# A change to a kernel

A Trainium2 kernel in raw Bass. Each change is traced through the code before it is run; then its result is given, and at the end why.

## The inputs

From the reference program:

~~~python
D_MODEL = 1024
BATCH = 1
SEQ = 512
DEPTH = 1
DEC_BATCH = 8
DEC_SEQ = 1
PAST_LEN = 4096
PAGE_SIZE = 128
F32 = jnp.float32
NORM_EPS = 1e-6
A_HEADS = 6
A_HEAD_DIM = 64
A_WIDTH = A_HEADS * A_HEAD_DIM
DILATED_GROUPS = ((128, 1), (512, 4), (2048, 16))
DIL_KEYS = 128
SWA_SPAN = 2048
B_HEADS = 4
B_HEAD_DIM = 64
B_WIDTH = B_HEADS * B_HEAD_DIM
SB_BLOCK = 128
SB_BIAS_INIT = -6.0
C_HEADS = 4
C_KEY_DIM = 64
C_VAL_DIM = 64
C_KEY_WIDTH = C_HEADS * C_KEY_DIM
C_VAL_WIDTH = C_HEADS * C_VAL_DIM
HGRN_CHUNK = 64
D_GROUPS = 4
D_GROUP_DIM = 64
D_WIDTH = D_GROUPS * D_GROUP_DIM
SGU_CHUNK = 128
N_BRANCH = 4
PROJ_SPLITS = (A_WIDTH, A_WIDTH, A_WIDTH, B_WIDTH, B_WIDTH, B_WIDTH, C_KEY_WIDTH, C_KEY_WIDTH, C_VAL_WIDTH, C_VAL_WIDTH, D_WIDTH, D_WIDTH)
IN_WIDTH = sum(PROJ_SPLITS)
N_EXPERTS = 64
TOP_K = 8
N_EXPERT_GROUPS = 8
TOPK_GROUPS = 4
EXPERT_DIM = 256
SHARED_DIM = 256
ROUTE_SCALE = 2.5
MOE_BLOCK = 128
~~~

The reference program's inputs, by name, type and shape:

~~~text
x_prompt: float32 [1, 512, 1024]
x_sample: float32 [8, 1, 1024]
c_prompt: float32 [1, 1024]
c_sample: float32 [8, 1024]
cache_swa_k: float32 [1, 8, 2048, 6, 64]
cache_swa_v: float32 [1, 8, 2048, 6, 64]
cache_sb_k: float32 [1, 320, 128, 4, 64]
cache_sb_v: float32 [1, 320, 128, 4, 64]
state_hgrn: float32 [1, 8, 4, 64, 64]
page_table: int32 [8, 32]
norm1_g: float32 [1, 1024]
norm2_g: float32 [1, 1024]
w_ada: float32 [1, 1024, 6144]
b_ada: float32 [1, 6144]
w_in: float32 [1, 1024, 3456]
a_q_norm_g: float32 [1, 64]
a_k_norm_g: float32 [1, 64]
sb_bias: float32 [1, 4]
c_lower_bounds: float32 [1, 256]
c_out_norm_g: float32 [1, 64]
sgu_w: float32 [1, 4, 128, 128]
sgu_b: float32 [1, 4, 128]
w_branch_a: float32 [1, 384, 1024]
w_branch_b: float32 [1, 256, 1024]
w_branch_c: float32 [1, 256, 1024]
w_branch_d: float32 [1, 256, 1024]
w_merge_gate: float32 [1, 1024, 4096]
b_merge_gate: float32 [1, 4096]
w_out: float32 [1, 1024, 1024]
w_router: float32 [1, 1024, 64]
b_router: float32 [1, 64]
w_exp_gate: float32 [1, 64, 1024, 256]
w_exp_up: float32 [1, 64, 1024, 256]
w_exp_down: float32 [1, 64, 256, 1024]
w_sh_gate: float32 [1, 1024, 256]
w_sh_up: float32 [1, 1024, 256]
w_sh_down: float32 [1, 256, 1024]
~~~

## The kernel

This version passes the check below. Parts that the changes do not touch are left out, as marked.

~~~python
from contextlib import ExitStack
import concourse.bass as bass
from concourse import mybir
ALU = mybir.AluOpType
ACT = mybir.ActivationFunctionType
F32 = mybir.dt.float32
I32 = mybir.dt.int32
U32 = mybir.dt.uint32
AX = mybir.AxisListType.X
P = 128
D = 1024
KC = D // P
SEQ = 512
NT = SEQ // P
NS = 8
TILES = NT + 1
TOK = SEQ + NS
AH, BH, CH, DG, HD = 6, 4, 4, 4, 64
AW, BW = AH * HD, BH * HD
# ... lines 20 to 24 left out
NE, TOPK, EG, TOPG = 64, 8, 8, 4
ED = 256
SUB = 64
LANES = 6
MAXP = 22
# ... lines 30 to 34 left out
NB = 4
# ... lines 36 to 39 left out
BR_K = [AW // P, BW // P, 2, 2]
BR_AT = [0, 3, 5, 7]
# ... lines 42 to 48 stand in the diff
idx_ready        bs_ov
 c_x c_ab c_e c_q c_k c_lev c_cp  c_kt c_ktc c_pv c_s c_raw c_sum c_sqrt hg_out
s0_in c_vd c_new
d_gelu d_o oT_ps oT_evac m_sig m_acc x2_in sh_out0 sh_out1 x1_out g_ps mod_b x1_ready
sh_gu sh_sg sh_h sh_hT sh_hTc sh_y sh_row
r_log r_sc r_mask r_pos r_tab_in r_tab r_ready
# ... lines 55 to 58 left out
        self.eng, self.sem, self.n = eng, sem, 0
# ... lines 60 to 67 left out
LAST_MIN = -(-TOK * TOPK // SUB) // LANES
# ... lines 69 to 80 left out
GATE_WINDOW, GATE_C = 44, 52
FILL = [("gate", u) for u in range(GATE_C)]
# ... lines 83 to 95 left out
def trunk(nc, A, O):
# ... lines 97 to 101 left out
    gated = nc.dram_tensor("gate_logits", (32, P, TOK), F32, kind="Internal").ap()
    modd = nc.dram_tensor("late_modulation", (9, 4 * D), F32, kind="Internal").ap()
    shared = nc.dram_tensor("shared_rows", (TOK, D), F32, kind="Internal").ap()
    x1d = nc.dram_tensor("x1_rows", (TOK, D), F32, kind="Internal").ap()
    yd = nc.dram_tensor("expert_rows", (TOK * TOPK, D), F32, kind="Internal").ap()
    with ExitStack() as ctx:
        sem = {n: ctx.enter_context(nc.semaphore(n)) for n in SEMS}
# ... lines 109 to 111 left out
        def view(off, dims, parts=P, dt=F32):
            n = 1
            for d in dims:
                n *= d
            ap = arena[0:parts, off:off + n]
            if dt is not F32:
                ap = ap.bitcast(dt)
            names = "abcd"[:len(dims)]
            if len(dims) > 1:
                kw = {names[i]: dims[i] for i in range(1, len(dims))}
                ap = ap.rearrange(f"p ({' '.join(names)}) -> p {' '.join(names)}", **kw)
            return ap
# ... lines 124 to 133 left out
        bank = [ctx.enter_context(nc.psum_tensor(f"bank{i}", [P, 512], F32)) for i in range(8)]
        ident, ones, tri_gt, tri_lt = new([P]), new([P]), new([P]), new([P])
# ... lines 136 to 149 left out
        HT = region(KC * TOK)
        hT = view(HT, [KC, TOK])
        MOD = region(3 * D)
        mod_sb = view(MOD, [3, D])
        ring = region(8192)
        X = region(5760)
        W = region(TILES * 1792)
        PV = region(TILES * 1664)
        T = region(14 * SEQ)
# ... lines 159 to 162 left out
        BS_Z = region(3 * AW)
        bs_z = view(BS_Z, [NS, 32, BH])
        xr = view(X, [TILES, D])
# ... lines 166 to 173 left out
        LATE_HALVES = [6, 5, 5]
# ... lines 175 to 234 left out
        c_S = view(W + 8192, [2, HD])
        c_tot = view(W + 8320, [2, NT])
# ... lines 237 to 245 stand in the diff
        HALF = TOK // 2
        row_half = [slice(0, HALF), slice(HALF, TOK)]
        oT = view(T, [9, TOK])
# ... lines 249 to 258 stand in the diff
        junk2 = view(PV + 7168, [D])
        sh_act = [view(T + 1024 + 512 * i, [ED]) for i in range(2)]
        shared_mid = [view(T + 1280 + 512 * i, [ED]) for i in range(2)]
        shared_midT = [view(T + 2048 + 256 * i, [2, P]) for i in range(2)]
        xg = [view(at, [D]) for at in (PV + 7168, RS, BS_Z)]
        xT = [view(HT + 4096 + 1024 * i, [KC, P]) for i in range(3)]
# ... lines 265 to 268 left out
        TAB = AM + NT * P
        last_p = view(TAB + 294, [1], 1, dt=I32)
        ORD = WR
        orders = view(ORD, [MAXB + 6, 6], dt=I32)
# ... lines 273 to 301 left out
        f_sem = [[("gp0", 128), ("gp1", 128), ("w_late", 80), ("x2_in", 32)],
# ... lines 303 to 312 left out
        def rows(t):
            return P if t < NT else NS
# ... lines 315 to 318 left out
        def _(sp):
            def load(dst, src, s):
                sp.dma_start(dst, src).then_inc(sem[s], 16)
            def w_panel(name, c0, w):
                return A[name][0, :, c0:c0 + w].rearrange("(c p) n -> p c n", p=P)
            def panel_load(kind, g):
                i = at_of[(kind, g)]
                half = panels[i][2]
                s = f"w_in{half}"
                if same_half[i]:
                    before, g0, _ = panels[same_half[i][-1]]
                    sp.wait_ge(sem["dense_out"], used_at[before](g0))
                dst = panel[half]
                if kind == "in":
                    w = min(PANEL, IN_W - g * PANEL)
                    load(dst[:, :, 0:w], w_panel("w_in", g * PANEL, w), s)
                elif kind == "out":
                    if g == 0:
                        sp.wait_ge(sem["fl_ps"], len(FILL))
                    else:
                        sp.wait_ge(sem["br_ps"], 24)
                    load(dst, w_panel("w_out", g * PANEL, PANEL), s)
            def gate_load(q):
                br, half, c0 = q // 2 % NB, q // 8, q % 2 * 2 * P
                if q == 1:
                    sp.wait_ge(sem["dense_out"], LATE_OUT)
                if q >= 2:
                    sp.wait_ge(sem["fl_ps"], gate_used(q - 2))
                load(gate_place(q), w_panel("w_merge_gate", br * D + half * PANEL + c0, 2 * P), f"gp{q % 2}")
            def late_load(n):
                if n == 0:
                    sp.wait_ge(sem["kvv_used"], 32 + NS)
                if n >= 3:
                    sp.wait_ge(sem["fl_ps"], FILL_AT[("ada", 4 + (n - 3) // 2)] + 1)
                g, r0 = 4 + n // 2, n % 2 * 4 * P
                load(late_half[n % 3], A["w_ada"][0, r0:r0 + 4 * P, g * PANEL:(g + 1) * PANEL].rearrange("(c p) n -> p c n", p=P), f"gl_in{n % 3}")
            def branch_load(k):
                half, br = k // NB, k % NB
                if k == 0:
                    sp.wait_ge(sem["fl_ps"], FILL_AT[("ada", 11)] + 1)
                if k >= 4:
                    sp.wait_ge(sem["br_ps"], 4 * (k - 4) + 4)
# ... lines 361 to 369 stand in the diff
                src = A["w_ada"][0, n % 2 * 4 * P:(n % 2 + 1) * 4 * P, n // 2 * PANEL:(n // 2 + 1) * PANEL]
                load(ada_half[n], src.rearrange("(c p) n -> p c n", p=P), ADA_SEM[n // 2])
            load(cs[0:NS, :], A["c_sample"], "c_in")
            load(cs[NS:NS + 1, :], A["c_prompt"], "c_in")
            load(xr[:, 0:NT, :], A["x_prompt"][0].rearrange("(t p) d -> p t d", p=P), "x_in")
            load(xr[0:NS, NT, :], A["x_sample"][:, 0, :], "x_in")
# ... lines 376 to 382 left out
            sp.wait_ge(sem["qk_norm"], TILES)
            sp.wait_ge(sem["dense_evac"], IN0_OUT + 5 * TILES)
            for n, (name, buf, c) in enumerate((("swa_k", pqk, AW), ("swa_v", pv, 0), ("sb_k", pqk, 2 * AW + BW), ("sb_v", pv, AW))):
                w = AW if n < 2 else BW
                sp.dma_start(O[name + "_p"].rearrange("(t p) n -> p t n", p=P), buf[:, 0:NT, c:c + w]).then_inc(sem["rows_out"], 16)
                sp.dma_start(O[name + "_s"], buf[0:NS, NT, c:c + w]).then_inc(sem["rows_out"], 16)
# ... lines 389 to 418 left out
            for two in range(2):
                load(c_S0[two * HD:two * HD + HD, :, :, :], A["state_hgrn"][0].rearrange("b (c two) k v -> two k b c v", two=2)[two], "s0_in")
            for n in range(3, 16):
                late_load(n)
                if n == 11:
# ... lines 424 to 429 stand in the diff
            sp.wait_ge(sem["c_new"], 2)
            for two in range(2):
                for c in range(2):
                    load(O["hgrn_s"].rearrange("b (c two) k v -> c two k b v", two=2)[c, two], c_new[two * HD:two * HD + HD, :, c, :], "s0_in")
# ... lines 434 to 448 stand in the diff
            sp.wait_ge(sem["rows_out"], 16 * 9)
            branch_load(2)
# ... lines 451 to 467 stand in the diff
            sp.wait_ge(sem["m_acc"], 32)
            load(w_shared_dn, w_panel("w_sh_down", 0, D), "w_late")
            for i, t in enumerate(ROW_ORDER):
                sp.wait_ge(sem["h_row"], TILES + i + 1)
                sp.dma_start(h2d[t * P:t * P + rows(t), :], hrow[i % 2][0:rows(t), :]).then_inc(sem[f"hro{i % 2}"], 16)
# ... lines 473 to 479 stand in the diff
            load(x1f[:, 0:NT, :], x1d[0:SEQ, :].rearrange("(t p) d -> p t d", p=P), "bada_in")
            load(x1f[0:NS, NT, :], x1d[SEQ:TOK, :], "bada_in")
            load(acc[NT][0:NS, :], shared[SEQ:TOK, :], "bada_in")
            sp.wait_ge(sem["gu_done"], last * 3 + 3)
            for t in range(NT):
                load(acc[t], shared[t * P:t * P + P, :], "bada_in")
            for q in range(3):
                sp.wait_ge(sem[f"yst{q}"], last * 16 + 16)
            for n in range(TILES * TOPK // 2):
# ... lines 489 to 495 left out
                load(fbuf[u % 2][kk][0:rows(t), :, :], yd.rearrange("(n k) d -> n k d", k=TOPK)[t * P:t * P + rows(t), 2 * kk:2 * kk + 2, :], f_sem[u % 2][kk][0])
            sp.wait_ge(sem["rows_out"], 16 * 9)
            sp.wait_ge(sem["hg_out"], 16 * 4)
            sp.wait_ge(sem["s0_in"], 16 * 6)
# ... lines 500 to 503 left out
        def _(pool):
# ... lines 505 to 544 left out
            for n in range(64):
# ... lines 546 to 555 left out
                elif n == 34:
                    pool.wait_ge(sem["t_ps"], 17)
                    pool.wait_ge(sem["bs_dve"], 4)
                    pool.wait_ge(sem["rows_out"], 16 * 8)
# ... lines 560 to 576 left out
            w_rows = [A[name][0].rearrange("e (p c) n -> (e p) (c n)", p=P) for name in ("w_exp_gate", "w_exp_up", "w_exp_down")]
            def weight_rows(dst, src, index, s):
                pool.indirect_dma_start(out=dst, out_offset=None, in_=src, bounds_check=NE * P - 1, oob_is_err=False,
                                        in_offset=bass.IndirectOffsetOnAxis(ap=index, axis=0)).then_inc(sem[s], 16)
            def load_gate_up(q, at, lanes=range(2)):
# ... lines 582 to 589 stand in the diff
                                        in_offset=bass.IndirectOffsetOnAxis(ap=at[:, 0:1], axis=0)).then_inc(sem[f"gather{q}"], 16)
            def block_scatter(q, at):
                pool.indirect_dma_start(out=yd, out_offset=bass.IndirectOffsetOnAxis(ap=at[:, 5:6], axis=0), in_=ybuf[q],
                                        in_offset=None, bounds_check=TOK * TOPK - 1, oob_is_err=False).then_inc(sem[f"yst{q}"], 16)
# ... lines 594 to 614 left out
            row = [orders[:, n, :] for n in range(8)]
            pool.wait_ge(sem["r_ready"], 1)
            last = pool.value_load(last_p, min_val=LAST_MIN - 1, max_val=MAXP - 2) + 1
            load_gate_up(0, row[1])
            load_down(0, row[2])
            pool.wait_ge(sem["x1_out"], 16 * (TILES + 2))
# ... lines 621 to 637 stand in the diff
            block_gather(1, row[4])
            pool.wait_ge(sem["gu_done"], 1)
            load_gate_up(0, row[4])
            pool.wait_ge(sem["x_t"], 3)
            block_gather(2, row[5])
# ... lines 643 to 673 left out
        def _(act):
            step = Chain(act, sem["act_chain"])
            fn = nc.scalar.activation
            def norm_stats(t, out):
                n = rows(t)
                step(fn(out[0:n], xr[0:n, t, :], ACT.Square, accum_out=ssq[0:n, t:t + 1]))
                fn(rstd[0:n, t:t + 1], ssq[0:n, t:t + 1], ACT.Sqrt, bias=eps_t[0:n], scale=1.0 / D).then_inc(sem["rstd_sqrt"], 1)
            def hT_copies(i, t, b):
                n = rows(t)
                for j in range(2):
                    act.wait_ge(sem["h_ps"], 2 * i + j + 1)
                    src = bank[b + j][:, 0:4 * n].rearrange("p (c n) -> p c n", n=n)
                    act.copy(hT[:, 4 * j:4 * j + 4, cols(t)], src).then_inc(sem["hT_evac"], 1)
# ... lines 687 to 696 left out
            for g in range(4):
                act.wait_ge(sem["dense_out"], g + 1)
                act.copy(mod_rows[:, g, :], bank[ADA_BANK[g]][:, 0:P]).then_inc(sem["dense_evac"], 1)
# ... lines 700 to 718 left out
            def columns(t):
                for j in range(4):
                    act.wait_ge(sem["t_ps"], 4 * t + j + 1)
                    w = 4 if j < 3 else 2
                    src = bank[2 + j][:, 0:P * w].rearrange("p (c n) -> p c n", n=P)
                    act.copy(tt[:, 4 * j:4 * j + w, cols(t)], src).then_inc(sem["t_evac"], 1)
            for i in range(7):
                for u in range(TILES):
                    rows_in(i, u)
                    if (i, u) == (5, 1):
# ... lines 729 to 731 left out
                        fn(bs_l, bs_l, ACT.Ln, bias=ones[:, 0:1]).then_inc(sem["bs_act"], 1)
                    if (i, u) == (5, 2):
                        for t in range(TILES):
                            act.wait_ge(sem["qk_sum"], t + 1)
                            n = rows(t)
                            fn(qk_ss[0:n, t, :], qk_ss[0:n, t, :], ACT.Sqrt, bias=eps_t[0:n], scale=1.0 / HD).then_inc(sem["qk_sqrt"], 1)
# ... lines 738 to 740 left out
            act.wait_ge(sem["t_ps"], 17)
            act.copy(tts, bank[2][:, 0:32].rearrange("p (c n) -> p c n", n=NS)).then_inc(sem["t_evac"], 1)
            act.wait_ge(sem["bs_dve"], 4)
            fn(bs_w, bs_e[1], ACT.Exp).then_inc(sem["bs_act"], 1)
            def gates_of_c():
# ... lines 746 to 748 left out
                fn(pv[0:NS, NT, 896:1152], pv[0:NS, NT, 896:1152], ACT.Silu).then_inc(sem["t_act"], 1)
# ... lines 750 to 752 left out
            def evict(f):
                kind, u = FILL[f]
                act.wait_ge(sem["fl_ps"], f + 1)
                if kind == "ada":
                    act.copy(late_raw[:, (u - 4) * P:(u - 3) * P], bank[f % 2][:, 0:P]).then_inc(sem["fl_evac"], 1)
                    return
                if kind == "new":
                    act.copy(c_vb[u], bank[f % 2][:, :].rearrange("p (b v) -> p b v", v=HD)).then_inc(sem["fl_evac"], 1)
                    return
                if kind == "read":
# ... lines 763 to 765 left out
                    last.then_inc(sem["fl_evac"], 1)
                    return
                if kind == "mix":
# ... lines 769 to 771 left out
                    last.then_inc(sem["fl_evac"], 1)
                    return
                j = u // 2
                half, br, m = j // 16, j // 4 % 4, j % 4
                if u % 2 == 0 and j >= 2:
                    act.wait_ge(sem[f"gst{j % 2}"], 16 * (j // 2))
                at = br * KC + half * 4 + m
                fn(gate_row(j)[:, row_half[u % 2]], bank[f % 2][:, 0:HALF], ACT.Identity, bias=bmg_t[:, at:at + 1]).then_inc(sem["fl_evac"], 1)
                if u % 2:
                    act.wait_ge(sem["fl_evac"], f + 1)
                    act.dma_start(gated[j], gate_row(j)).then_inc(sem[f"gst{j % 2}"], 16)
            NI = AH * NT
            act.wait_ge(sem["rows_out"], 16 * 8)
# ... lines 785 to 792 left out
            for i in range(NI):
# ... lines 794 to 797 left out
                act.copy(a_prT[i % 2][:, 0:w, :], bank[6][:, 0:w * P].rearrange("p (c n) -> p c n", n=P)).then_inc(sem["a_ptc"], 1)
# ... lines 799 to 805 left out
            act.wait_ge(sem["t_act"], 1)
# ... lines 807 to 809 left out
            def b_logits(h):
# ... lines 811 to 817 left out
                fn(bl[h % 2], bl[h % 2], ACT.Ln, bias=ones[:, 0:1]).then_inc(sem["b_l"], 1)
            b_logits(0)
            for h in range(BH):
# ... lines 821 to 830 left out
                act.copy(orow[:, 0:NT, c0:c0 + HD], bank[B_SET[h % 2]][:, 0:NT * HD].rearrange("p (t n) -> p t n", n=HD)).then_inc(sem["b_o"], 1)
# ... lines 832 to 838 left out
            fn(cx[0], cx[0], ACT.Ln, bias=ones[:, 0:1]).then_inc(sem["c_prep"], 1)
# ... lines 840 to 847 left out
            act.copy(as_pT[0:NS, 3, :], bank[5][0:NS, 144:192]).then_inc(sem["s_act"], 1)
# ... lines 849 to 854 left out
                    evict(f)
            fn(c_tot, cb.rearrange("p c (t n) -> p c t n", n=P)[:, :, :, P - 1], ACT.Exp).then_inc(sem["c_ab"], 1)
# ... lines 857 to 862 stand in the diff
                act.wait_ge(sem["c_sum"], k + 1)
                fn(c_ss[0:n, t, :], c_ss[0:n, t, :], ACT.Sqrt, bias=eps_t[0:n], scale=1.0 / HD).then_inc(sem["c_sqrt"], 1)
            for t in range(NT):
                act.wait_ge(sem["c_pv"], 2 * t + 1)
                for two in range(2):
                    o4 = orow[:, t, 640:896].rearrange("p (c two v) -> p c two v", two=2, v=HD)[:, :, two, :]
# ... lines 869 to 873 left out
            act.wait_ge(sem["s0_in"], 16 * 6)
            for t in range(NT):
                for j in range(3):
                    act.wait_ge(sem["oT_ps"], 3 * t + j + 1)
                    w = 4 if j < 2 else 1
                    act.copy(oT[:, 4 * j:4 * j + w, cols(t)], bank[OT_BANK[j]][:, 0:P * w].rearrange("p (c n) -> p c n", n=P)).then_inc(sem["oT_evac"], 1)
# ... lines 880 to 887 stand in the diff
                for c in range(2):
                    last = act.copy(first[:, c * 512:c * 512 + 512], bank[b + c][:, :])
# ... lines 890 to 893 left out
            def router_scores(i):
# ... lines 895 to 897 left out
                fn(r_s[0:n, t, :], bank[6 + i % 2][0:n, 0:NE], ACT.Sigmoid).then_inc(sem["r_sc"], 1)
            def sh_gate(t):
                act.wait_ge(sem["sh_gu"], t + 1)
                if t >= 2:
                    act.wait_ge(sem["sh_h"], t - 1)
                if t < NT:
                    last = fn(sh_act[t % 2], bank[2 + t % 2][:, 0:ED], ACT.Silu)
# ... lines 905 to 921 stand in the diff
            spread(2, gain2b, 6)
            spread(3, shift2b, 4)
            hT_copies(TILES, NT, 4)
            for i in range(1, TILES):
                row_stats(i)
                router_scores(i - 1)
                if i == TILES - 1:
# ... lines 929 to 940 stand in the diff
                act.wait_ge(sem["gu_done"], i + 1)
                if later(p):
                    act.wait_ge(sem["m_h"], i - 2)
                fn(sgate[q], bank[gu_bank[q]][:, 0:ED], ACT.Silu).then_inc(sem["m_sg"], 1)
            def rows_half(p, q):
# ... lines 946 to 949 left out
                act.copy(xT[q][:, 0:4, :], bank[0][:, :].rearrange("p (c n) -> p c n", n=P)).then_inc(sem["x_ca"], 1)
            def result_half(p, q):
# ... lines 952 to 955 left out
                act.copy(ybuf[q][:, 0:512], bank[5][:, :]).then_inc(sem["y_a"], 1)
            def middle(p, q):
# ... lines 958 to 961 left out
                act.copy(hmT[q], bank[4][:, 0:2 * P].rearrange("p (c n) -> p c n", n=P)).then_inc(sem["m_hTc"], 1)
            def block(p, q, front=True, back=True):
# ... lines 964 to 966 left out
                if back:
                    result_half(*block_at(p, q, -1))
# ... lines 969 to 974 stand in the diff
                for q in range(3):
# ... lines 976 to 984 left out
            for u, t in enumerate(F_ORDER):
                act.wait_ge(sem["f_acc"], u + 1)
                dst = O["y_p"][t * P:t * P + P, :] if t < NT else O["y_s"]
                act.dma_start(dst, x1f[0:rows(t), t, :]).then_inc(sem["out_done"], 16)
        @blk.vector
        def _(dve):
# ... lines 991 to 999 left out
            def unit_row(t):
# ... lines 1001 to 1005 left out
                ts_(hrow[t % 2][0:n], xr[0:n, t, :], rstd[0:n, t:t + 1], None, ALU.mult).then_inc(sem["h_row"], 1)
# ... lines 1007 to 1046 left out
            for k in range(2):
# ... lines 1048 to 1054 left out
                tt_(hT[:, cc, SEQ:TOK], hT[:, cc, SEQ:TOK], modT[:, 0, cc, 0:NS], ALU.add).then_inc(sem["mod_gain"], 1)
# ... lines 1056 to 1095 left out
            d8 = ident[0:NS, 0:NS]
# ... lines 1097 to 1117 left out
                    dve.wait_ge(sem["qk_sum"], t)
                step(tt_(qk_sq[0:n], qk, qk, ALU.mult))
                dve.tensor_reduce(qk_ss[0:n, t, :], qk_sq[0:n].rearrange("p (h d) -> p h d", d=HD), AX, ALU.add).then_inc(sem["qk_sum"], 1)
# ... lines 1121 to 1123 left out
                dve.wait_ge(sem["qk_sqrt"], t + 1)
# ... lines 1125 to 1129 left out
                last.then_inc(sem["qk_norm"], 1)
            dve.wait_ge(sem["qk_norm"], TILES)
# ... lines 1132 to 1148 left out
            dve.wait_ge(sem["rows_out"], 16 * 8)
            dve.wait_ge(sem["t_ps"], 17)
# ... lines 1151 to 1217 left out
            tt_(as_qd, rows_s[0:NS, 0:AW].unsqueeze(1).to_broadcast([NS, NS, AW]), d8.unsqueeze(2).to_broadcast([NS, NS, AW]), ALU.mult).then_inc(sem["qd_ready"], 1)
# ... lines 1219 to 1222 left out
            for b in range(NS):
                dve.wait_ge(sem["qb_ps"], NS + b + 1)
                dve.wait_ge(sem[f"w_br{b % 4}"], 48 * (b // 4 + 1))
                tt_(as_prod, view(kvbuf[b % 4], [3, AW]), bank[2 + b % 2][:, 0:AW].unsqueeze(1).to_broadcast([P, 3, AW]), ALU.mult).then_inc(sem["kvk_used"], 1)
# ... lines 1227 to 1255 left out
            def c_copies(L):
# ... lines 1257 to 1259 left out
                for h in range(CH):
                    dve.copy_predicated(c_att[:, h, :, :], lmask[:, L:L + 1, :].to_broadcast([P, NT, P]),
                                        bank[2 + (CH * L + h) % 6][:, :].rearrange("p (t n) -> p t n", n=P)).then_inc(sem["c_cp"], 1)
# ... lines 1263 to 1269 stand in the diff
                step(tt_(c_vb[hp], c_vb[hp], cs_k[:, hp, :].unsqueeze(2).to_broadcast([P, NS, HD]), ALU.mult))
                tt_(c_new[:, :, hp, :], c_new[:, :, hp, :], c_vb[hp], ALU.add).then_inc(sem["c_new"], 1)
            def between_levels(L):
                if L == 1:
                    c_values(0)
                    tt_(c_qd, tts[:, 0:2, :].unsqueeze(2).to_broadcast([P, 2, NS, NS]), d88.unsqueeze(1).to_broadcast([P, 2, NS, NS]), ALU.mult)
                if L == 2:
                    dve.wait_ge(sem["s0_in"], 32)
# ... lines 1278 to 1280 left out
                if L == 3:
                    dve.wait_ge(sem["fl_ps"], FILL_AT[("new", 0)] + 1)
# ... lines 1283 to 1294 left out
                if L == 7:
                    dve.wait_ge(sem["fl_evac"], FILL_AT[("mix", 1)] + 1)
                    step(tt_(orow[:, 0:NT, 896:1152], orow[:, 0:NT, 896:1152], pv[:, 0:NT, 1152:1408], ALU.mult))
            c_decay(0)
            for L in range(9):
                if L < 8:
                    if L >= 1:
                        dve.wait_ge(sem["c_q"], L)
                        dve.wait_ge(sem["c_k"], L)
                    else:
                        for i in range(2):
                            dve.wait_ge(sem[f"gst{i}"], 16 * (GATE_C // 4))
# ... lines 1307 to 1310 left out
                    tt_(cq1[L % 2], qz, cx[L % 2], ALU.mult).then_inc(sem["c_q"], 1)
# ... lines 1312 to 1324 left out
            def c_squares(k, t):
                n = rows(t)
                if t == NT:
                    dve.wait_ge(sem["fl_evac"], FILL_AT[("read", 0)] + 1)
# ... lines 1329 to 1357 left out
            for j in range(32):
                half, br, m = j // 16, j // 4 % 4, j % 4
                if m == 0:
                    dve.wait_ge(sem["m_sig"], j // 4 + 1)
                dve.wait_ge(sem["br_ps"], j + 1)
# ... lines 1363 to 1373 left out
            dve.wait_ge(sem["x2_in"], 32)
# ... lines 1375 to 1394 left out
                    dve.wait_ge(sem["sh_hT"], t - 1)
# ... lines 1396 to 1399 left out
                last.then_inc(sem["sh_h"], 1)
# ... lines 1401 to 1476 left out
            lanes = bank[7][:, 0:LANES * MAXP].rearrange("p (s n) -> p s n", n=2)
            ts_(orders[:, 1:MAXB + 1, 1:3], lanes, pcol, float(MISS), ALU.add, ALU.add)
            ts_(orders[:, 2:MAXB + 2, 3:5], lanes, pcol, float(MISS), ALU.add, ALU.add).then_inc(sem["r_ready"], 1)
# ... lines 1480 to 1499 left out
            for t in range(TILES):
# ... lines 1501 to 1508 left out
                tt_(hb[0:n], hb[0:n], row_code[0:n, t, :].unsqueeze(2).to_broadcast([n, TOPK, MAXB]), ALU.mult).then_inc(sem["r_tab_in"], 1)
            dve.wait_ge(sem["r_tab"], TILES + 1)
            step(ts_(orders[:, 5:MAXB + 5, 5], bank[6][:, 0:MAXB], -1.0, float(TOK * TOPK), ALU.mult, ALU.add))
            ts_(orders[:, 0:MAXB, 0], orders[:, 5:MAXB + 5, 5], 3, None, ALU.logical_shift_right).then_inc(sem["r_ready"], 1)
            sh_mid(4)
            dve.wait_ge(sem["r_ready"], 2)
            dve.wait_ge(sem["x1_out"], 16 * (TILES + 2))
# ... lines 1516 to 1534 left out
            def block(p, q, front=True, back=True):
                middle(p, q)
                if front:
                    rows_half(*block_at(p, q, 1))
                if back:
# ... lines 1540 to 1545 stand in the diff
                for q in range(3):
                    block(p, q)
# ... lines 1548 to 1579 left out
        def _(pe):
            mm, tr = pe.matmul, pe.transpose
# ... lines 1582 to 1591 left out
            tr(bank[3][:, 0:24], bg_rows, ident[0:24, 0:24]).then_inc(sem["p_ps"], 1)
# ... lines 1593 to 1599 left out
            def modulation_columns(g):
                pe.wait_ge(sem["dense_evac"], g + 1)
                tr(bank[ADA_BANK[g]][:, P:2 * P], mod_rows[:, g, :], ident).then_inc(sem["bc_ps"], 1)
# ... lines 1603 to 1651 left out
            def bs_spread(b):
# ... lines 1653 to 1656 left out
                mm(bank[4 + b % 2][:, 0:BW], ones[0:NS, :], bs_qd[:, b, :], start=True, stop=True).then_inc(sem["qb_ps"], 1)
            def columns(t):
                pe.wait_ge(sem["qk_norm"], t + 1)
# ... lines 1660 to 1662 left out
                for j in range(4):
                    if t:
                        pe.wait_ge(sem["t_evac"], 4 * (t - 1) + j + 1)
                    for c in range(4 if j < 3 else 2):
                        last = tr(bank[2 + j][:, c * P:(c + 1) * P], pqk[:, t, (4 * j + c) * P:(4 * j + c + 1) * P], ident)
                    last.then_inc(sem["t_ps"], 1)
# ... lines 1669 to 1679 left out
            pe.wait_ge(sem["t_evac"], 13)
            for c in range(4):
                last = tr(bank[2][:, c * NS:(c + 1) * NS], pqk[0:NS, NT, 1280 + c * P:1280 + (c + 1) * P], ident[0:NS, 0:NS])
            last.then_inc(sem["t_ps"], 1)
            def head(h):
                return slice(h % 2 * HD, h % 2 * HD + HD)
            def fill(f):
                kind, u = FILL[f]
                o = bank[f % 2]
                if f >= 2:
                    pe.wait_ge(sem["fl_evac"], f - 1)
# ... lines 1691 to 1697 stand in the diff
                        j = h % 2 * 32
                        for b in range(NS):
                            last = mm(o[j:j + NS, h * HD:(h + 1) * HD], c_qd[head(h), h // 2, b, :], c_new[head(h), b, h // 2, :], start=(b == 0), stop=(b == NS - 1))
# ... lines 1701 to 1709 left out
                else:
                    for c in range(KC):
                        n = 2 * (u - 4) + c // 4
                        if c % 4 == 0:
                            pe.wait_ge(sem[f"gl_in{n % 3}"], 16 * (n // 3 + 1))
                        for j in range(4):
                            last = mm(o[32 * j:32 * j + 9, 0:P], cT[:, c, :], late_half[n % 3][:, c % 4, j * P:(j + 1) * P], start=(c == 0), stop=(c == KC - 1))
                last.then_inc(sem["fl_ps"], 1)
            NI = AH * NT
            pe.wait_ge(sem["t_evac"], 17)
# ... lines 1720 to 1799 left out
            for b in range(NS):
                if b >= 2:
                    pe.wait_ge(sem["kvk_used"], 32 + b - 1)
                mm(bank[2 + b % 2][:, 0:AW], ones[0:NS, :], as_qd[:, b, :], start=True, stop=True).then_inc(sem["qb_ps"], 1)
# ... lines 1804 to 1832 left out
            for L in range(8):
                if L < 7:
                    pe.wait_ge(sem["c_q"], L + 1)
# ... lines 1836 to 1855 left out
            pe.wait_ge(sem["c_q"], 8)
# ... lines 1857 to 1875 left out
            for t in range(NT):
                pe.wait_ge(sem["d_o"], t + 2)
                for j in range(3):
# ... lines 1879 to 1882 left out
                    last.then_inc(sem["oT_ps"], 1)
            for c in range(4):
                last = tr(bank[7][:, c * NS:(c + 1) * NS], orow[0:NS, NT, (5 + c) * P:(6 + c) * P], ident[0:NS, 0:NS])
            last.then_inc(sem["oT_ps"], 1)
            pe.wait_ge(sem["oT_evac"], 13)
            pe.wait_ge(sem["fl_evac"], len(FILL))
            for j in range(32):
# ... lines 1890 to 1900 left out
                last.then_inc(sem["br_ps"], 1)
# ... lines 1902 to 1925 left out
            def sh_gu(t, part=range(KC)):
                if t == 0:
                    pe.wait_ge(sem["w_late"], 80)
                    pe.wait_ge(sem["x1_ready"], 2 * TILES - 2)
                if t >= 2:
                    pe.wait_ge(sem["sh_h"], t - 1)
                for c in part:
                    if t < NT:
                        last = mm(bank[2 + t % 2][:, :], hT[:, c, cols(t)], w_shared_gu[:, c, :], start=(c == 0), stop=(c == KC - 1))
                    for j in range(4) if t == NT else ():
# ... lines 1936 to 1958 stand in the diff
                pe.wait_ge(sem["r_mask"], TILES - 1)
                for t in range(TILES):
# ... lines 1961 to 1974 left out
            def lane_items():
                pe.wait_ge(sem["r_tab_in"], 1)
                mm(bank[7][:, 0:LANES * MAXP], ones, r_cells, start=True, stop=True).then_inc(sem["r_tab"], 1)
# ... lines 1978 to 1997 left out
            routed(TILES - 1)
# ... lines 1999 to 2009 stand in the diff
            slot_rows(1)
            slot_rows(2)
# ... lines 2012 to 2022 stand in the diff
                    pe.wait_ge(sem["x_ca"], p * 3 + q)
                    pe.wait_ge(sem["x_cv"], p * 3 + q)
                for c in range(KC):
                    ins = tr(bank[c // 4][:, (c % 4) * P:(c % 4 + 1) * P], xg[q].rearrange("p (n c) -> p c n", c=KC)[:, c, :], ident)
# ... lines 2027 to 2060 left out
            def block(p, q, front=True, back=True):
                gate_up(p, q)
                if front:
                    rows_transposed(*block_at(p, q, 1))
# ... lines 2065 to 2072 stand in the diff
                for q in range(3):
                    block(p, q)
# ... lines 2075 to 2122 left out
~~~

## The check

Each version is built for the chip and then run in the instruction-level simulator with its race detector on. The run must end, and the outputs must be finite and agree with the reference within bounds. A version can fail by a data race, a semaphore race, a deadlock, NaN or inf, wrong values, a read of memory that it has not written, or a refusal by the build. The simulator fills memory that was never written with NaN and refuses most reads of bytes that still belong to an earlier tile.

## Change 1, to the kernel above

~~~diff
--- before.py
+++ after.py
@@ -42,7 +42,7 @@
 LEVELS = [64, 32, 16, 8, 4, 2, 1]
 SEMS = """p_ps p_ready c_prep bs_pe bs_act bs_dve s_act s_soft s_trans const_ready params_in x_in c_in bada_in silu_c     dense_out dense_evac
 mod_gain bc_ps rstd_sqrt h_row h_ps hT_evac hro0 hro1
-w_in0 w_in1 w_br0 w_br1 w_br2 w_br3 gp0 gp1 fl_ps fl_evac gst0 gst1 modd_out w_late gl_in0 gl_in1 gl_in2 br_ps qk_sum qk_sqrt qk_norm t_ps t_evac t_act rows_out
+w_in0 w_in1 w_br0 w_br1 w_br2 w_br3 gp0 gp1 fl_ps fl_evac gst0 gst1 modd_out w_late gl_in0 gl_in1 gl_in2 gl_first br_ps qk_sum qk_sqrt qk_norm t_ps t_evac t_act rows_out
 a_s a_nm a_exp a_p a_pt a_ptc a_pv a_o
 b_z b_l b_lk b_after b_sum b_e b_a b_pv b_o
     kvk_used kvv_used qd_ready qb_ps as_used       as_ov as_pv as_o
@@ -237,9 +237,9 @@
         c_qd = view(W + 8328, [2, NS, NS])
         cs_lf, cs_k = view(W + 8720, [2, NS]), view(W + 8736, [2, NS])
         c_ss = view(W + 8488, [TILES, CH])
-        c_vdiag = view(T + 2048, [2, NS, HD], NS)
-        c_S0 = view(T + 3072, [NS, 2, HD])
-        c_new = view(T + 4096, [NS, 2, HD])
+        c_vdiag = [view(at, [NS, HD], NS) for at in (MOD + 2 * TOK, BS_Z + 1152)]
+        c_S0 = view(T + 2048, [NS, 2, HD])
+        c_new = view(T + 3072, [NS, 2, HD])
         c_vb = [view(AM + 512 * hp, [NS, HD]) for hp in range(2)]
         c_sq = view(W + 4096, [CH, HD])
         OT_BANK = [2, 3, 6]
@@ -249,10 +249,13 @@
         mT = view(W, [KC, TOK])
         gate_rows = [[view(at + TOK * i, [TOK]) for i in range(2)] for at in (W + 7680, MOD)]
         late_raw = mod_sb[:, 2, :]
-        gate_group = [view(at, [4, TOK]) for at in (HT, HT + 2080, T + 4680)]
+        gate_group = [view(at, [4, TOK]) for at in (T + 4680, HT, HT + 2080)]
         tmp_m = [view(W + 4160 + 520 * i, [TOK]) for i in range(2)]
         acc = [view(at, [D]) for at in (PV, PV + D, PV + 2 * D, PV + 3 * D, HT + 5 * D)]
-        sh = [view(PV + D * i, [D]) for i in range(2)]
+        sh = [view(at, [D]) for at in (PV, PV + D, PV, X + 4 * D, PV + 4 * D)]
+        SH_BANK = [(0, 1), (0, 1), (0, 1), (6, 7), (3,)]
+        SH_COLUMNS = [4, 4, 4, 5, 4]
+        sh_stored = ["sh_out0", "sh_out1", "sh_out0", "sh_out1", "sh_out1"]
         x1_part = view(PV + 2048, [D])
         w_shared_gu, w_shared_dn = view(PV + 3072, [KC, PANEL]), view(W + 4160, [2, D])
         g1b, gain2b, shift2b = view(AM, [D]), view(RS, [D]), view(BS_Z, [D])
@@ -361,9 +364,12 @@
                 name = "w_branch_" + "abcd"[br]
                 load(branch_panel[k % 4][:, 0:BR_K[br], :], w_panel(name, half * PANEL, PANEL), f"w_br{k % 4}")
             def gate_back(k):
-                if k >= 3:
+                if k < 3:
+                    for i in range(2):
+                        sp.wait_ge(sem[f"gst{i}"], 32 * (k + 1))
+                else:
                     sp.wait_ge(sem["m_acc"], 4 * (k - 3) + 4)
-                load(gate_group[k % 3], gated[4 * k:4 * k + 4].rearrange("m p n -> p m n"), f"gl_in{k % 3}")
+                load(gate_group[k % 3], gated[4 * k:4 * k + 4].rearrange("m p n -> p m n"), f"gl_in{k % 3}" if k else "gl_first")
             def ada_load(n):
                 if n == 6:
                     sp.wait_ge(sem["dense_out"], 1)
@@ -424,6 +430,8 @@
                     gate_load(15)
             branch_load(0)
             branch_load(1)
+            sp.wait_ge(sem["c_q"], 8)
+            gate_back(0)
             sp.wait_ge(sem["fl_evac"], FILL_AT[("ada", 11)] + 1)
             for j in range(4):
                 load(modd.rearrange("r (g j x) -> j r g x", j=4, x=P)[j], late_raw[32 * j:32 * j + 9, :].rearrange("p (g x) -> p g x", x=P), "modd_out")
@@ -434,15 +442,15 @@
             sp.wait_ge(sem["c_s"], NT)
             for two in range(2):
                 load(O["hgrn_p"].rearrange("(c two) k v -> two k c v", two=2)[two], c_S[two * HD:two * HD + HD, :, :], "hg_out")
-            for i in range(2):
-                sp.wait_ge(sem[f"gst{i}"], 256)
-            gate_back(0)
+            sp.wait_ge(sem["fl_ps"], len(FILL))
             gate_back(1)
-            panel_load("out", 0)
+            gate_back(2)
             sp.wait_ge(sem["d_gelu"], 1)
             sp.dma_start(O["sgu_v_s"], pv[0:NS, NT, 1408:1664]).then_inc(sem["rows_out"], 16)
             sp.wait_ge(sem["modd_out"], 96)
             load(mod_sb[0:9, 2, :], modd[:, 0:D], "bada_in")
+            for i in range(2):
+                sp.wait_ge(sem[f"gst{i}"], 256)
             load(mod_sb[0:9, 0:2, :].rearrange("p a b -> p (a b)"), modd[:, D:3 * D], "bada_in")
             load(gate2, modd[:, 3 * D:4 * D], "bada_in")
             sp.wait_ge(sem["d_o"], TILES)
@@ -451,17 +459,17 @@
             branch_load(3)
             load(bada2.rearrange("p a b -> p (a b)"), A["b_ada"][0, 2 * D:6 * D].partition_broadcast(9), "bada_in")
             load(g9b, A["norm2_g"][0].partition_broadcast(9), "bada_in")
-            sp.wait_ge(sem["s0_in"], 16 * 6)
-            gate_back(2)
-            sp.wait_ge(sem["oT_ps"], 13)
-            load(xr[:, 0:NT, :], A["x_prompt"][0].rearrange("(t p) d -> p t d", p=P), "x2_in")
-            load(xr[0:NS, NT, :], A["x_sample"][:, 0, :], "x2_in")
             for k in range(4, 8):
                 branch_load(k)
                 gate_back(k - 1)
+                if k == 5:
+                    sp.wait_ge(sem["oT_ps"], 13)
+                    load(xr[:, 0:NT, :], A["x_prompt"][0].rearrange("(t p) d -> p t d", p=P), "x2_in")
+                    load(xr[0:NS, NT, :], A["x_sample"][:, 0, :], "x2_in")
                 if k == 6:
-                    panel_load("out", 1)
+                    panel_load("out", 0)
             gate_back(7)
+            panel_load("out", 1)
             sp.wait_ge(sem["mod_gain"], 7)
             load(w_shared_gu[:, :, 0:ED], w_panel("w_sh_gate", 0, ED), "w_late")
             load(w_shared_gu[:, :, ED:2 * ED], w_panel("w_sh_up", 0, ED), "w_late")
@@ -473,7 +481,7 @@
                 load(x1d[t * P:t * P + rows(t), :], xr[0:rows(t), t, :], "x1_out")
             for t in range(TILES):
                 sp.wait_ge(sem["sh_row"], t + 1)
-                load(shared[t * P:t * P + rows(t), :], sh[t % 2][0:rows(t), :], f"sh_out{t % 2}")
+                load(shared[t * P:t * P + rows(t), :], sh[t][0:rows(t), :], sh_stored[t])
             sp.wait_ge(sem["r_ready"], 1)
             last = sp.value_load(last_p, min_val=LAST_MIN - 1, max_val=MAXP - 2) + 1
             sp.wait_ge(sem["gu_done"], last * 3 + 2)
@@ -582,8 +590,8 @@
                 for lane in lanes:
                     for m in range(2):
                         weight_rows(wgu[2 * q + lane][:, m, :, :].rearrange("p c n -> p (c n)"), w_rows[m], at[:, 1 + lane:2 + lane], f"wg{q}")
-            def load_down(q, at):
-                for lane in range(2):
+            def load_down(q, at, lanes=range(2)):
+                for lane in lanes:
                     weight_rows(wdn[2 * q + lane].rearrange("p c n -> p (c n)"), w_rows[2], at[:, 3 + lane:4 + lane], f"wd{q}")
             def block_gather(q, at):
                 pool.indirect_dma_start(out=xg[q], out_offset=None, in_=h2d, bounds_check=TOK - 1, oob_is_err=False,
@@ -621,17 +629,20 @@
             load_gate_up(1, row[2], range(1))
             pool.wait_ge(sem["sh_gu"], TILES)
             load_gate_up(1, row[2], range(1, 2))
+            load_down(1, row[3], range(1))
             pool.wait_ge(sem["r_ready"], 2)
             pool.wait_ge(sem["hro0"], 16 * 3)
             pool.wait_ge(sem["hro1"], 16 * 2)
             for q in range(3):
                 block_gather(q, row[q])
+            load_down(2, row[4], range(1, 2))
+            pool.wait_ge(sem["sh_out0"], 32)
+            pool.wait_ge(sem["sh_out1"], 16)
+            load_gate_up(2, row[3], range(1))
             pool.wait_ge(sem["sh_y"], TILES)
-            load_down(1, row[3])
-            pool.wait_ge(sem["sh_out0"], 48)
-            pool.wait_ge(sem["sh_out1"], 32)
-            load_gate_up(2, row[3])
-            load_down(2, row[4])
+            load_down(1, row[3], range(1, 2))
+            load_gate_up(2, row[3], range(1, 2))
+            load_down(2, row[4], range(1))
             pool.wait_ge(sem["x_t"], 1)
             block_gather(0, row[3])
             pool.wait_ge(sem["x_t"], 2)
@@ -857,6 +868,8 @@
             for j in range(2):
                 act.wait_ge(sem["c_kt"], j + 1)
                 act.copy(c_krow[:, 4 * j:4 * j + 4, :], bank[6 + j][:, :].rearrange("p (c n) -> p c n", n=P)).then_inc(sem["c_ktc"], 1)
+            act.wait_ge(sem["gl_first"], 16)
+            fn(gate_group[0], gate_group[0], ACT.Sigmoid).then_inc(sem["m_sig"], 1)
             evict(FILL_END[0])
             def c_root(k, t):
                 n = rows(t)
@@ -880,8 +893,8 @@
             act.wait_ge(sem["oT_ps"], 13)
             act.copy(oT[:, 5:9, SEQ:TOK], bank[7][:, 0:32].rearrange("p (c n) -> p c n", n=NS))
             act.copy(oT[:, 0:5, SEQ:TOK], os_T).then_inc(sem["oT_evac"], 1)
-            for k in range(8):
-                act.wait_ge(sem[f"gl_in{k % 3}"], 16 * (LATE_HALVES[k % 3] + k // 3 + 1))
+            for k in range(1, 8):
+                act.wait_ge(sem[f"gl_in{k % 3}"], 16 * (LATE_HALVES[k % 3] + (k // 3 + 1 if k % 3 else k // 3)))
                 fn(gate_group[k % 3], gate_group[k % 3], ACT.Sigmoid).then_inc(sem["m_sig"], 1)
             def spread(k, first, b):
                 act.wait_ge(sem["g_ps"], k)
@@ -905,17 +918,21 @@
                 for j in range(2) if t == NT else ():
                     last = fn(sh_act[t % 2][0:NS, j * P:(j + 1) * P], bank[2 + t % 2][32 * j:32 * j + NS, 0:P], ACT.Silu)
                 last.then_inc(sem["sh_sg"], 1)
+            def sh_columns(t):
+                n, both = rows(t), bank[SH_COLUMNS[t]][:, 0:2 * rows(t)]
+                act.wait_ge(sem["sh_hT"], t + 1)
+                act.copy(shared_midT[t % 2][:, :, 0:n], both.rearrange("p (c n) -> p c n", n=n)).then_inc(sem["sh_hTc"], 1)
             def sh_result(t):
-                n = rows(t)
-                act.wait_ge(sem["sh_hT"], t + 1)
-                act.copy(shared_midT[t % 2][:, :, 0:n], bank[4][:, 0:2 * n].rearrange("p (c n) -> p c n", n=n)).then_inc(sem["sh_hTc"], 1)
                 act.wait_ge(sem["sh_y"], t + 1)
-                if t >= 2:
-                    act.wait_ge(sem[f"sh_out{t % 2}"], 16 * (t // 2))
+                if t == 2:
+                    act.wait_ge(sem["sh_out0"], 16)
+                if t == 3:
+                    act.wait_ge(sem["sh_out1"], 16)
+                    act.wait_ge(sem["x1_out"], 16 * (TILES + 2))
                 for m in range(2) if t < NT else ():
-                    last = act.copy(sh[t % 2][:, m * 512:(m + 1) * 512], bank[m][:, :])
+                    last = act.copy(sh[t][:, m * 512:(m + 1) * 512], bank[SH_BANK[t][m]][:, :])
                 for j in range(4) if t == NT else ():
-                    last = act.copy(sh[t % 2][0:NS, j * 256:(j + 1) * 256], bank[0][32 * j:32 * j + NS, 0:256])
+                    last = act.copy(sh[t][0:NS, j * 256:(j + 1) * 256], bank[SH_BANK[t][0]][32 * j:32 * j + NS, 0:256])
                 last.then_inc(sem["sh_row"], 1)
             spread(1, g1b, 4)
             row_stats(0)
@@ -929,12 +946,19 @@
                     sh_gate(0)
                 hT_copies(TILES + i, ROW_ORDER[i], 4)
             router_scores(TILES - 1)
-            for t in range(TILES):
-                if t + 1 < TILES:
-                    sh_gate(t + 1)
+            for t in range(2):
+                sh_gate(t + 1)
+                sh_columns(t)
                 sh_result(t)
+            sh_gate(3)
+            sh_gate(4)
+            sh_columns(2)
+            sh_columns(3)
+            sh_result(2)
+            sh_columns(4)
+            sh_result(3)
+            sh_result(4)
             act.wait_ge(sem["r_ready"], 2)
-            act.wait_ge(sem["x1_out"], 16 * (TILES + 2))
             last = act.value_load(last_p, min_val=LAST_MIN - 1, max_val=MAXP - 2) + 1
             def gate(p, q):
                 i = p * 3 + q
@@ -969,6 +993,7 @@
                 middle(p, q)
             rows_half(0, 0)
             block(0, 0, back=False)
+            act.wait_ge(sem["sh_out1"], 48)
             for i in range(1, 6):
                 block(i // 3, i % 3)
             with act.Fori(2, last) as p:
@@ -1263,7 +1288,7 @@
             vc = pv[0:NS, NT, 640:896].rearrange("p (h v) -> p h v", v=HD)
             def c_values(hp):
                 for two in range(2):
-                    last = tt_(c_vdiag[:, two, :, :], vc[:, 2 * hp + two:2 * hp + two + 1, :].to_broadcast([NS, NS, HD]), d8.unsqueeze(2).to_broadcast([NS, NS, HD]), ALU.mult)
+                    last = tt_(c_vdiag[two], vc[:, 2 * hp + two:2 * hp + two + 1, :].to_broadcast([NS, NS, HD]), d8.unsqueeze(2).to_broadcast([NS, NS, HD]), ALU.mult)
                 last.then_inc(sem["c_vd"], 1)
             def c_state(hp):
                 dve.wait_ge(sem["fl_evac"], FILL_AT[("new", hp)] + 1)
@@ -1540,6 +1565,7 @@
                     result_half(*block_at(p, q, -1))
             rows_half(0, 0)
             block(0, 0, back=False)
+            dve.wait_ge(sem["sh_out1"], 48)
             for i in range(1, 6):
                 block(i // 3, i % 3)
             with dve.Fori(2, last) as p:
@@ -1691,7 +1717,7 @@
                 if kind == "new":
                     pe.wait_ge(sem["c_vd"], u + 1)
                     for two in range(2):
-                        last = mm(o[two * HD:two * HD + HD, :], ones[0:NS, 0:HD], c_vdiag[:, two, :, :].rearrange("p b v -> p (b v)"), start=True, stop=True)
+                        last = mm(o[two * HD:two * HD + HD, :], ones[0:NS, 0:HD], c_vdiag[two].rearrange("p b v -> p (b v)"), start=True, stop=True)
                 elif kind == "read":
                     pe.wait_ge(sem["c_new"], 2)
                     for h in range(CH):
@@ -1936,23 +1962,27 @@
                         last = mm(bank[2 + t % 2][32 * j:32 * j + NS, 0:P], hT[:, c, cols(t)], w_shared_gu[:, c, j * P:(j + 1) * P], start=(c == 0), stop=(c == KC - 1))
                 if part[-1] == KC - 1:
                     last.then_inc(sem["sh_gu"], 1)
-            def sh_down(t):
+            def sh_columns(t):
+                n, both = rows(t), bank[SH_COLUMNS[t]][:, 0:2 * rows(t)]
+                pe.wait_ge(sem["sh_h"], t + 1)
+                if t in (1, 2):
+                    pe.wait_ge(sem["sh_hTc"], t)
+                if t > 2:
+                    pe.wait_ge(sem["sh_hTc"], t - 1)
+                for c in range(2):
+                    last = tr(both[:, c * n:(c + 1) * n], shared_mid[t % 2][0:n, c * P:(c + 1) * P], ident[0:n, 0:n])
+                last.then_inc(sem["sh_hT"], 1)
+            def sh_product(t):
                 n = rows(t)
-                pe.wait_ge(sem["sh_h"], t + 1)
-                if t:
-                    pe.wait_ge(sem["sh_hTc"], t)
-                for c in range(2):
-                    last = tr(bank[4][:, c * n:(c + 1) * n], shared_mid[t % 2][0:n, c * P:(c + 1) * P], ident[0:n, 0:n])
-                last.then_inc(sem["sh_hT"], 1)
                 pe.wait_ge(sem["sh_hTc"], t + 1)
-                if t:
+                if t in (1, 2):
                     pe.wait_ge(sem["sh_row"], t)
                 for m in range(2) if t < NT else ():
                     for c in range(2):
-                        last = mm(bank[m][:, :], shared_midT[t % 2][:, c, :], w_shared_dn[:, c, m * 512:(m + 1) * 512], start=(c == 0), stop=(c == 1))
+                        last = mm(bank[SH_BANK[t][m]][:, :], shared_midT[t % 2][:, c, :], w_shared_dn[:, c, m * 512:(m + 1) * 512], start=(c == 0), stop=(c == 1))
                 for c in range(2) if t == NT else ():
                     for j in range(4):
-                        last = mm(bank[0][32 * j:32 * j + NS, 0:256], shared_midT[t % 2][:, c, 0:n], w_shared_dn[:, c, j * 256:(j + 1) * 256], start=(c == 0), stop=(c == 1))
+                        last = mm(bank[SH_BANK[t][0]][32 * j:32 * j + NS, 0:256], shared_midT[t % 2][:, c, 0:n], w_shared_dn[:, c, j * 256:(j + 1) * 256], start=(c == 0), stop=(c == 1))
                 last.then_inc(sem["sh_y"], 1)
             last_rows = bank[6][:, 0:2 * NE]
             def positions_early():
@@ -1999,11 +2029,13 @@
             sh_gu(1)
             positions_early()
             positions_late()
-            sh_down(0)
+            sh_columns(0)
             sh_gu(2, range(2))
+            sh_product(0)
             lane_items()
+            sh_columns(1)
             sh_gu(2, range(2, KC))
-            sh_down(1)
+            sh_product(1)
             sh_gu(3, range(4))
             slot_rows(0)
             sh_gu(3, range(4, KC))
@@ -2012,11 +2044,15 @@
             sh_gu(4)
             slot_rows(3)
             slot_rows(4)
-            for t in range(2, TILES):
-                sh_down(t)
+            sh_columns(2)
+            sh_columns(3)
+            pe.wait_ge(sem["r_ready"], 1)
+            last = pe.value_load(last_p, min_val=LAST_MIN - 1, max_val=MAXP - 2) + 1
+            sh_product(2)
+            sh_columns(4)
             pe.wait_ge(sem["r_ready"], 2)
-            pe.wait_ge(sem["sh_row"], TILES)
-            last = pe.value_load(last_p, min_val=LAST_MIN - 1, max_val=MAXP - 2) + 1
+            sh_product(3)
+            sh_product(4)
             def rows_transposed(p, q):
                 pe.wait_ge(sem[f"gather{q}"], p * 16 + 16 * (ALL_GATHERED[q] + 1))
                 if later(p) or q:
@@ -2065,8 +2101,10 @@
                 if back:
                     down(*block_at(p, q, -1))
                 middle_transposed(p, q)
+            pe.wait_ge(sem["sh_row"], 3)
             rows_transposed(0, 0)
             block(0, 0, back=False)
+            pe.wait_ge(sem["sh_row"], TILES)
             for i in range(1, 6):
                 block(i // 3, i % 3)
             with pe.Fori(2, last) as p:
~~~

### Trace

1. The diff, in order:
 - SEMS gains `gl_first`.
 - `c_vdiag` splits into MOD+1040 and BS_Z+1152. `c_S0` moves to T+2048 and `c_new` to T+3072.
 - `gate_group` rotates to T+4680, HT, HT+2080.
 - `sh` gets five places; `SH_BANK`, `SH_COLUMNS` and `sh_stored` are new.
 - `gate_back` gets gst waits and `gl_first` for k=0. SP calls it earlier; the out panels and `x2_in` move later.
 - SP stores `sh[t]` with `sh_stored`. Pool splits `load_down` and the q=2 gate/up load by lane.
 - Act does an early Sigmoid, then `range(1, 8)`. `sh_columns` separates from `sh_result`, and the x1_out wait moves.
 - Act and DVE wait `sh_out1` 48 after block 0. DVE and PE use the split `c_vdiag`.
 - PE has `sh_columns`/`sh_product`, a new order, and sh_row waits 3 and TILES.

2. Gate semaphores. Late halves n=0..15 give counts 6, 5, 5, which is LATE_HALVES. k=1 waits gl_in1 at 16*6, and k=2 waits gl_in2 at 16*6. k=3 waits gl_in0 at 16*(6+1), the first gate load there, since k=0 uses `gl_first`. k=6 waits 16*8 and k=7 waits 16*8. m_sig still totals 1+7=8, and DVE's j=0 needs 1.

3. Can gst 32 pass before gated[0:4] has landed? Rows 0 and 2 use gst0, rows 1 and 3 use gst1. `evict` waits gst at 16*(j//2) before refilling row j, so the store of row 4 starts only after row 2 is complete. Partial increments therefore cannot mix. k=1 needs 64 and k=2 needs 96 by the same rule. SP waits for 256 before any k≥3 load.

4. Addresses. `gate_group[0]` is T+4680..6760. `oT` ends at T+4680 and `c_new` now ends at T+4096, so the removed s0_in wait no longer protects this group. SP waits c_q 8 first, which DVE raises after the eighth query product. Some readers of the C columns of `tt` (chunks 10..13) are in left-out lines. The printed L=7 product is the one that raises the count. Groups 1 and 2 cover HT..HT+4160 and are loaded after `fl_ps` reaches len(FILL), so PE gate fills have finished reading `hT`.

5. Could SP and act block each other? Act waits gl_first before `evict(FILL_END[0])`. SP needs c_q 8, two stores per gst semaphore, and the ada-11 fill through `branch_load(0)`. DVE L=0 already waits gst at 16*13, well above 32. DVE L=7 waits for mix-1 evacuation. The FILL order is left out, so where ada 11 falls cannot be checked; nothing printed shows a cycle.

6. `c_vdiag`. Each part holds 8*64=512 words. MOD+1040..1552 lies above the gate rows (MOD..1040) and below `late_raw` (MOD+2048). The later load over mod_sb rows 0 and 1 follows fl_ps len(FILL), hence the last PE read. BS_Z+1152 starts exactly where that region ends; its neighbour is left out. The second write, c_values(1), has its printed guard in `fl_ps` for new 0. `c_S0` and `c_new` use the formerly occupied T columns; act writes `oT` only after s0_in 96.

7. Merge loop. `gate_back(3)` waits m_acc 4, `gate_back(7)` waits m_acc 20. The x2_in load at k=5 follows oT_ps 13, already needed for br_ps 4. DVE waits x2_in only after j=31. The output panels come after loads that branch products need, and mT is not complete before br_ps 32. No cycle appears.

8. Shared columns on PE. t=0,1,2,4 use bank 4 and t=3 uses bank 5. t=1 waits sh_hTc 1, t=2 waits 2, t=4 waits 3: act has then copied columns 2 out of bank 4. t=3 needs sh_h 4. `shared_midT[0]` for t=2 is written after act saw sh_y 1, and for t=4 after sh_y 3. `shared_midT[1]` for t=3 is written after sh_y 2.

9. Does the new order hang? Act: gate1, col0, res0, gate2, col1, res1, gate3, gate4, col2, col3, res2, col4, res3, res4. PE completes sh_gu 2 before product 1, so act's gate2 and col1 can run. sh_gu(4) waits sh_h 3, available after gate2. PE columns 2 and 3 need sh_h 3 and 4. Product 2 needs sh_hTc 3 and sh_row 2. DVE's `sh_mid(4)` needs sh_hT 3, given by columns 2, and then PE columns 4 proceeds. Act res2 needs sh_y 3, already raised by then. It closes.

10. Result banks. Product 2 reuses banks 0,1 after sh_row 2. Product 3 writes 6,7 after r_ready 2: DVE's printed read of bank 6 precedes that increment and its bank 7 lane read precedes r_ready 1. Product 4 writes bank 3, whose t=3 gate data is consumed by sh_h 4, waited in columns 3. `rows_transposed(0,0)` uses banks 0,1 after sh_row 3. Block 0 also writes `gu_bank[0]`, whose number is left out; bank 2 would be free by sh_h 5.

11. Row buffers. `sh[2]` reuses PV after sh_out0 16. `sh[3]` is X+4096..5120, the last xr tile, written after x1_out 112; SP issues its x1 stores ahead of shared stores. `sh[4]` at PV+4096 overlaps `w_shared_gu`, but sh_y 5 follows all gate/up products. Stores on sh_out1 are t=1,3,4. Act waits 16 before producing row 3, so t=1's count cannot be filled by t=3's. Later waits are at 48. sh_out0 totals 32, and the pool's wait matches. Left-out f_sem rows cannot be checked for these names.

12. Pool. After sh_out0 32 and sh_out1 16, rows 0..2 are stored, so PV..PV+2048 is free, and sh_gu TILES frees the panel at PV+3072. The loads after sh_y TILES are the ones that may touch `w_shared_dn`. wd and wg totals are unchanged, and lane column 3+lane stays matched to its lane. The early wdn[2] and wdn[5] addresses are left out. PE's value load after r_ready 1 matches the pool's existing use. Act and DVE wait sh_out1 48 before block 1, protecting row 4's buffer from later block writes.

13. No printed fault remains. The riskiest access is the early load of T+4680, held against DVE's query products by `sp.wait_ge(sem["c_q"], 8)`; next is row 3 in the x1 tile, held by the x1_out wait. Residual doubt lies in unseen addresses. The forecast is a pass.

Verdict before the run: it passes the check (chance of passing: 76 in 100).

### Result

The version passed the check. It also gave the right result on a Trainium2 chip.

## Why change 1 passed

A near version failed with a data race:

~~~text
PsumBankConflict: PSUM bank conflict (core 0): Activation READ(bank4) and the earlier PE WRITE(bank4) both use PSUM bank 4, partitions 0-31, and nothing orders them: the earlier instruction is PE instruction #2788 and engine Activation is only synchronized with PE instructions through #2786.
Prior Instruction I-7959 :  PE Matmult out=[dt.float32@bank4_set+384:[[512, 128], [1, 128]]] in=[dt.float32@arena_set:[[53200, 128], [1, 128]], dt.float32@arena_set+45005:[[53200, 128], [1, 128]]] start_tensor_calc=True stop_tensor_calc=True is_transpose=True tile_size=(128, 128) tile_position=(0, 0)  update:S[sh_hT]++1
[cut]
~~~

From that version to this one:

~~~diff
--- before.py
+++ after.py
@@ -254,5 +254,6 @@
         acc = [view(at, [D]) for at in (PV, PV + D, PV + 2 * D, PV + 3 * D, HT + 5 * D)]
         sh = [view(at, [D]) for at in (PV, PV + D, PV, X + 4 * D, PV + 4 * D)]
-        SH_BANK = [(0, 1), (0, 1), (0, 1), (5, 7), (3,)]
+        SH_BANK = [(0, 1), (0, 1), (0, 1), (6, 7), (3,)]
+        SH_COLUMNS = [4, 4, 4, 5, 4]
         sh_stored = ["sh_out0", "sh_out1", "sh_out0", "sh_out1", "sh_out1"]
         x1_part = view(PV + 2048, [D])
@@ -919,7 +920,7 @@
                 last.then_inc(sem["sh_sg"], 1)
             def sh_columns(t):
-                n, half = rows(t), bank[4][:, t % 2 * 256:t % 2 * 256 + 2 * rows(t)]
+                n, both = rows(t), bank[SH_COLUMNS[t]][:, 0:2 * rows(t)]
                 act.wait_ge(sem["sh_hT"], t + 1)
-                act.copy(shared_midT[t % 2][:, :, 0:n], half.rearrange("p (c n) -> p c n", n=n)).then_inc(sem["sh_hTc"], 1)
+                act.copy(shared_midT[t % 2][:, :, 0:n], both.rearrange("p (c n) -> p c n", n=n)).then_inc(sem["sh_hTc"], 1)
             def sh_result(t):
                 act.wait_ge(sem["sh_y"], t + 1)
@@ -1963,10 +1964,12 @@
                     last.then_inc(sem["sh_gu"], 1)
             def sh_columns(t):
-                n, half = rows(t), bank[4][:, t % 2 * 256:t % 2 * 256 + 2 * rows(t)]
+                n, both = rows(t), bank[SH_COLUMNS[t]][:, 0:2 * rows(t)]
                 pe.wait_ge(sem["sh_h"], t + 1)
-                if t >= 2:
+                if t in (1, 2):
+                    pe.wait_ge(sem["sh_hTc"], t)
+                if t > 2:
                     pe.wait_ge(sem["sh_hTc"], t - 1)
                 for c in range(2):
-                    last = tr(half[:, c * n:(c + 1) * n], shared_mid[t % 2][0:n, c * P:(c + 1) * P], ident[0:n, 0:n])
+                    last = tr(both[:, c * n:(c + 1) * n], shared_mid[t % 2][0:n, c * P:(c + 1) * P], ident[0:n, 0:n])
                 last.then_inc(sem["sh_hT"], 1)
             def sh_product(t):
~~~

The easiest place to break is the shared expert's column transposes. PE issues `sh_columns(2)` and `sh_columns(3)` back to back, while Activation copies each result out.

In the near version both used `bank[4]`, at column offsets 0 and 256. For t=3 PE waited only `sh_hTc` 2, so nothing held it until Activation's copy of t=2, which raises `sh_hTc` to 3. The message shows that shape: a PE transpose at `bank4_set+384`, the second half of an odd t, updating `sh_hT`, against an Activation read of bank 4. The ids fit t=3 likely: two transposes per t, with Activation synchronized through #2786 and the write at #2788.

The rule comes from the message and from the Trainium skill's PSUM page: two engines on one bank and quadrant conflict even at disjoint columns. Separate halves do not help.

Here `SH_COLUMNS = [4, 4, 4, 5, 4]` puts t=3 in bank 5. t=1 and t=2 wait `sh_hTc` 1 and 2. t=4 returns to bank 4 after `pe.wait_ge(sem["sh_hTc"], t - 1)`, which is 3, so the bank 4 copy of t=2 is done. The copy of t=3 may still run, but in bank 5. `SH_BANK` for row 3 becomes (6, 7), clear of bank 5.

The trace in hindsight. The forecast was right. Step 8 decided it: t=3 in bank 5, and t=4 behind `sh_hTc` 3.

Step 7 is false in "The output panels come after loads that branch products need": `panel_load("out", 0)` is issued at k=6, before `branch_load(7)`, `gate_back(6)` and `gate_back(7)`. It is harmless there, as its printed waits need no branch product.

Step 9 is false in "already raised by then": Activation can reach `sh_result(2)` first. PE's product 2 needs only `r_ready` 1, `sh_hTc` 3 and `sh_row` 2, so it still arrives.

The pass supports the doubts left open by left-out lines in steps 4, 5, 6, 10, 11 and 12 (readers of T, fill order, the neighbour of `BS_Z`, `gu_bank`, `f_sem`, `wdn`), without proving each one.

To carry over. When transposes are issued ahead of another engine's copies, check for each PSUM bank, not each column range, that the semaphore count waited on covers the last copy out of that bank.
